# A change to a kernel

A Trainium2 kernel in Tile. Each change is traced through the code before it is run; then its result is given, and at the end why.

## The inputs

From the reference program:

~~~python
D_MODEL = 1024
BATCH = 1
SEQ = 256
DEPTH = 2
N_HEADS = 8
KV_HEADS = 2
GROUP = N_HEADS // KV_HEADS
HEAD_DIM = 64
Q_DIM = N_HEADS * HEAD_DIM
KV_DIM = KV_HEADS * HEAD_DIM
WINDOW = 128
BLOCK = 128
NUM_BUCKETS = 32
MAX_DISTANCE = 128
CONV_DIM = 512
CONV_WIDTH = 31
N_BRANCHES = 2
GATE_DIM = N_BRANCHES * D_MODEL
IN_DIM = Q_DIM + 2 * KV_DIM + 2 * CONV_DIM + GATE_DIM
D_FF = 2816
PLE_DIM = 256
NEG_INF = -1e9
kernel_name = "hybrid_gated_swa_conformer_encoder"
_drawn_inputs = setup_inputs
def setup_inputs(seed: int = 0) -> dict:
    key = jax.random.key(seed)
    ks = jax.random.split(key, 26)
    f32 = jnp.float32
    def w(k, shape, fan_in):
        return jax.random.normal(k, shape, f32) * (fan_in ** -0.5)
    def gain(k, shape):
        return 1.0 + 0.02 * jax.random.normal(k, shape, f32)
    L, D = DEPTH, D_MODEL
    return {
        "x": jax.random.normal(ks[0], (BATCH, SEQ, D), f32),
        "p": jax.random.normal(ks[1], (DEPTH, BATCH, SEQ, PLE_DIM), f32),
        "rel_bias": 0.1 * jax.random.normal(ks[2], (NUM_BUCKETS, N_HEADS), f32),
        "norm_ffn1": gain(ks[3], (L, D)),
        "w_ffn1_in": w(ks[4], (L, D, 2 * D_FF), D),
        "w_ffn1_out": w(ks[5], (L, D_FF, D), D_FF),
        "norm_mix": gain(ks[6], (L, D)),
        "w_in": w(ks[7], (L, D, IN_DIM), D),
        "q_norm": gain(ks[8], (L, HEAD_DIM)),
        "k_norm": gain(ks[9], (L, HEAD_DIM)),
        "sink": 0.5 * jax.random.normal(ks[10], (L, N_HEADS), f32),
        "conv_w": w(ks[11], (L, CONV_WIDTH, CONV_DIM), CONV_WIDTH),
        "conv_b": 0.02 * jax.random.normal(ks[12], (L, CONV_DIM), f32),
        "conv_ln_g": gain(ks[13], (L, CONV_DIM)),
        "conv_ln_b": 0.02 * jax.random.normal(ks[14], (L, CONV_DIM), f32),
        "w_attn_out": w(ks[15], (L, Q_DIM, D), Q_DIM),
        "w_conv_out": w(ks[16], (L, CONV_DIM, D), CONV_DIM),
        "w_o": w(ks[17], (L, D, D), D),
        "norm_ffn2": gain(ks[18], (L, D)),
        "w_ffn2_in": w(ks[19], (L, D, 2 * D_FF), D),
        "w_ffn2_out": w(ks[20], (L, D_FF, D), D_FF),
        "norm_pe": gain(ks[21], (L, D)),
        "w_pe_gate": w(ks[22], (L, D, D), D),
        "w_pe_proj": w(ks[23], (L, PLE_DIM, D), PLE_DIM),
    }
def setup_inputs(seed=0):
    import zlib
    import numpy as np
    out = dict(_drawn_inputs(seed))
    spreads = {}
    factors = {'rel_bias': 8.0,
     'norm_ffn1': 5.686,
     'norm_mix': 6.101,
     'q_norm': 8.0,
     'k_norm': 8.0,
     'sink': 8.0,
     'conv_b': 14.215,
     'conv_ln_g': 18.909,
     'conv_ln_b': 24.563,
     'norm_ffn2': 6.232,
     'norm_pe': 64.0}
    for name, (base, spread) in spreads.items():
        noise = np.random.default_rng([zlib.crc32(name.encode()), seed]).standard_normal(out[name].shape)
        drawn = base * np.exp(spread * noise) if base else spread * noise
        out[name] = __import__('jax').numpy.asarray(drawn.astype(out[name].dtype))
    for name, factor in factors.items():
        out[name] = (out[name] * factor).astype(out[name].dtype)
    return out
~~~

## The kernel

This version passes the check below. Parts that the changes do not touch are left out, as marked.

~~~python
import math
from contextlib import ExitStack
import concourse.bass as bass
import concourse.tile as tile
from concourse import mybir
from concourse.masks import make_identity
from concourse._compat import with_exitstack
F32 = mybir.dt.float32
F32R = mybir.dt.float32r
AF = mybir.ActivationFunctionType
ALU = mybir.AluOpType
AX = mybir.AxisListType
P = 128
T = 256
NT = T // P
D = 1024
KD = D // P
L = 2
FF = 2816
KF = FF // P
HD = 64
QD = 512
CD = 512
KC = CD // P
TAPS = 31
PAD = TAPS // 2
GROUP = 4
NH = 8
PLE = 256
NREL = 512
NEG = -1e9
N = 512
LOOK = 6
# ... lines 34 to 40 stand in the diff
    def __init__(self, tc, raw_pool, w_pool):
        self.tc, self.nc = tc, tc.nc
        self.raw_pool, self.w_pool = raw_pool, w_pool
        self.units, self.specs = [], []
        self.raw, self.ready, self.held, self.hooks = {}, {}, {}, []
        self.next_load = self.next_prep = self.next_get = 0
        self.rest, self.pin, self.lag = 0, None, 0
# ... lines 48 to 61 left out
    def prep_upto(self, i):
        nc = self.nc
        while self.next_prep <= min(i, len(self.specs) - 1):
# ... lines 65 to 68 left out
            lo = self.w_pool.tile([P, 2 * N], F32R, name="w_lo")
            hv = hi[:, : k * n].rearrange("p (k n) -> p k n", n=n)
            lv = lo[:, : k * n].rearrange("p (k n) -> p k n", n=n)
            for u, k0, s0, d0, w in pieces:
                src = self.raw[u][:, k0 : k0 + k, s0 : s0 + w]
                parts = (
# ... lines 75 to 88 left out
    def later(self, n, fn):
        self.hooks.append((self.next_get + n - 1, fn))
    def finish(self):
        for _, fn in self.hooks:
            fn()
        self.hooks = []
# ... lines 95 to 97 left out
        self.hooks = [h for h in self.hooks if h[0] > i]
        for fn in due:
# ... lines 100 to 107 left out
def encoder_kernel(ctx: ExitStack, tc: tile.TileContext, a: dict, out: bass.AP):
    nc = tc.nc
    PS = bass.MemoryType.PSUM
    const = ctx.enter_context(tc.tile_pool(name="const", bufs=1))
    raw_pool = ctx.enter_context(tc.tile_pool(name="raw_pool", bufs=RAW_BUFS))
    w_pool = ctx.enter_context(tc.tile_pool(name="w_pool", bufs=W_BUFS))
    xp = ctx.enter_context(tc.tile_pool(name="xp", bufs=1))
    tmp = ctx.enter_context(tc.tile_pool(name="tmp", bufs=2))
    dram = ctx.enter_context(tc.tile_pool(name="dram", bufs=1, space=bass.MemoryType.DRAM))
    accp = ctx.enter_context(tc.tile_pool(name="accp", bufs=3, space=PS))
    trp = ctx.enter_context(tc.tile_pool(name="trp", bufs=2, space=PS))
    def acc_tile(name):
        return accp.tile([P, NT, N], F32, name=name, tag="acc")
    def tr_tile(name):
        return trp.tile([P, N], F32, name=name, tag="tr")
    def tok(t):
        return slice(t * P, (t + 1) * P)
    def cols(c):
        return slice(c * N, (c + 1) * N)
    ident = const.tile([P, P], F32, name="ident")
# ... lines 128 to 143 stand in the diff
            if name in ("q_norm", "k_norm"):
                for hf in range(2):
                    load(tile_[r0 : r0 + L, hf * HD : (hf + 1) * HD], a[name])
                r0 += L
                continue
# ... lines 149 to 163 stand in the diff
    def rows_of(w, k0, k, c0, n):
        return w[k0 * P : (k0 + k) * P, c0 : c0 + n].rearrange("(k p) n -> p k n", p=P)
    def block(w, k0, k, c0):
        u = ws.unit(k, N, [(whole, rows_of(w, k0, k, c0, N))])
        for i in range(0, k, 2):
# ... lines 169 to 175 stand in the diff
            ])
            for i in range(0, k, 2):
                ws.spec(2, N, [(u, i, 0, 0, N)])
    def ffn_specs(w_in, w_out, quick=False):
        for j in range(KF // 2):
            twin(w_in, j * 256, FF + j * 256, quick and j == 0)
        for c in range(2):
            for k0 in range(0, KF, 4):
                block(w_out, k0, min(4, KF - k0), c * N)
    def mix_specs(l):
# ... lines 186 to 197 stand in the diff
                block(w, k0, 4, g0 + c * N)
        w = a["w_attn_out"][l]
        for c in range(2):
            src = w[:, cols(c)].rearrange("(v c p) n -> v p c n", v=2, p=HD)
            u = ws.unit(KC, N, [
                (lambda v: v[0:HD], src[0]),
                (lambda v: v[HD : 2 * HD], src[1]),
            ])
            for i in range(0, KC, 2):
                ws.spec(2, N, [(u, i, 0, 0, N)])
        for c in range(2):
            block(a["w_conv_out"][l], 0, KC, c * N)
        for c in range(2):
            for k0 in (0, 4):
# ... lines 212 to 227 stand in the diff
    nc.gpsimd.memset(eps5, 1e-5)
    def pcol(name, l, k):
        c0, n = col[name]
        return par[:, c0 + l * n + k : c0 + l * n + k + 1]
    def parts(pool, k, name, **kw):
        return (
            pool.tile([P, k, T], F32R, name=name + "h", **{n: (v + "h" if n == "tag" else v) for n, v in kw.items()}),
            pool.tile([P, k, T], F32R, name=name + "l", **{n: (v + "l" if n == "tag" else v) for n, v in kw.items()}),
        )
    def mm3(ps, x, kx, t, w, k, first, last):
        (xh, xl), (wh, wl) = x, w
        xh, xl = xh[:, kx, tok(t)], xl[:, kx, tok(t)]
        nc.tensor.matmul(ps, xh, wh[:, k, :], start=first, stop=False)
        nc.tensor.matmul(ps, xh, wl[:, k, :], start=False, stop=False)
        nc.tensor.matmul(ps, xl, wh[:, k, :], start=False, stop=last)
    pending = []
# ... lines 244 to 252 stand in the diff
                held.append((w, done, k))
            else:
                for i in range(k):
                    for t in range(NT):
                        mm3(acc[:, t, :n], x, done + i, t, w, i, done + i == 0, done + i == n_k - 1)
            if done == 0:
                flush()
            done += k
        for t in range(NT):
            for w, k0, k in held:
                for i in range(k):
                    mm3(acc[:, t, :n], x, k0 + i, t, w, i, k0 + i == 0, k0 + i == n_k - 1)
            if held and after:
                after(t)
    def split(dst, src):
# ... lines 268 to 299 stand in the diff
            nc.gpsimd.tensor_scalar(out=m, in0=m, scalar1=1e-6, scalar2=None, op0=ALU.add)
            self.r = tmp.tile([P, NT], F32, name="r_x")
            nc.scalar.activation(out=self.r, in_=m, func=AF.Sqrt)
            nc.vector.reciprocal(out=self.r, in_=self.r)
            newton(self.r, m, NT)
            self.eps = tmp.tile([P, NT], F32, name="eps_x")
# ... lines 306 to 330 stand in the diff
            load(cw_ld[:, l, :], a["conv_w"][l].rearrange("t (c p) -> (t c) p", p=P))
        onehot = hp.tile([33, NREL], F32, name="onehot")
        load(onehot, a["onehot"])
        rb = const.tile([33, NH], F32, name="rb")
        nc.gpsimd.memset(rb[32:33, :], NEG)
        load(rb[0:32, :], a["rel_bias"])
        sink = const.tile([P, L * NH], F32, name="sink")
        load(sink, a["sink"].rearrange("l h -> (l h)").partition_broadcast(P))
# ... lines 339 to 345 stand in the diff
        for l in range(L):
            ps = tr_tile("ps_cw")
            nc.tensor.transpose(ps[:, : TAPS * KC], cw_ld[:, l, :], ident[: TAPS * KC, : TAPS * KC])
            nc.scalar.copy(out=cw[:, l].rearrange("p t c -> p (t c)"), in_=ps[:, : TAPS * KC])
        late["cw"] = cw
        kg = const.tile([P, L], F32, name="kg")
        cq, ck = col["q_norm"][0], col["k_norm"][0]
        nc.vector.scalar_tensor_tensor(
            out=kg, in0=par[:, cq : cq + L], scalar=HD ** -0.5, in1=par[:, ck : ck + L], op0=ALU.mult, op1=ALU.mult
        )
        late["kg"] = kg
        ps = tr_tile("ps_rb")
# ... lines 358 to 371 stand in the diff
            def evac():
                hh = tmp.tile([P, NT, 256], F32, name="hh")
                for t in range(NT):
                    sg = tmp.tile([P, 256], F32, name="sg")
                    nc.scalar.activation(out=sg, in_=acc[:, t, :256], func=AF.Silu, scale=x.rt(t))
                    nc.vector.scalar_tensor_tensor(
                        out=hh[:, t, :], in0=acc[:, t, 256:], scalar=x.rt(t), in1=sg, op0=ALU.mult, op1=ALU.mult
                    )
                def turn_h():
                    ps = tr_tile("ps_h").rearrange("p (f t) -> p f t", f=2)
                    for f in range(2):
                        for t in range(NT):
# ... lines 384 to 390 stand in the diff
                hooks[j]()
            gate_up(j)
        nm = nxt()
        def add(t, c, acc):
            xs = x_tok[:, t, cols(c)]
            nc.vector.scalar_tensor_tensor(out=xs, in0=acc[:, t, :], scalar=0.5, in1=xs, op0=ALU.mult, op1=ALU.add)
        return update(nm, KF, h, add, DOWN_TAIL)
    def update(nm, n_k, x, add, tail):
        turns = []
# ... lines 400 to 413 left out
    def mix(l, st, nxt):
        u = st.x
        cw, kg, bias, sink = (late[n] for n in ("cw", "kg", "bias", "sink"))
        with tc.tile_pool(name="mix_pool", bufs=1) as mp:
            cpad = mp.tile([P, KC, T + 2 * PAD], F32, name="cpad", tag="cpad")
            nc.gpsimd.memset(cpad[:, :, 0:PAD], 0.0)
            nc.gpsimd.memset(cpad[:, :, PAD + T :], 0.0)
            y = mp.tile([P, KC, T], F32, name="y")
            background = tc.cur_priority + BACKGROUND
            ws.lag = WEIGHTS_LAG
# ... lines 424 to 430 stand in the diff
                else:
                    nc.vector.scalar_tensor_tensor(
                        out=y[:, i, :], in0=src, scalar=w, in1=y[:, i, :], op0=ALU.mult, op1=ALU.add
                    )
            def conv_in(i):
                acc = acc_tile("ps_c")
                def evac():
                    cc = tmp.tile([P, NT, 256], F32, name="hh")
                    for t in range(NT):
                        sg = tmp.tile([P, 256], F32, name="sg")
# ... lines 441 to 444 left out
                    def turn_c():
                        ps = tr_tile("ps_ct").rearrange("p (f t) -> p f t", f=2)
# ... lines 447 to 451 left out
                        for t in range(TAPS):
                            for f in range(2):
                                tc.cur_priority = background + KC * t + i + f
                                tap(i + f, t)
                        tc.cur_priority = p0
                    ws.later(1, turn_c)
                chunk(acc, KD, u)
                pending.append(evac)
            conv_in(0)
            vt = mp.tile([P, 2, P], F32, name="vt")
            kn = mp.tile([P, 2, P], F32, name="kn")
            kT = mp.tile([P, T], F32, name="kT")
            def head_norms(ps, heads):
                n = 2 * heads
                ms = tmp.tile([P, n], F32, name="ms", tag=f"ms{n}", bufs=1)
                r = tmp.tile([P, n], F32, name="rh", tag=f"rh{n}", bufs=1)
                for t in range(2):
# ... lines 469 to 474 left out
                for t in range(2):
                    s = slice(t * heads, (t + 1) * heads)
                    nc.gpsimd.tensor_scalar(
                        out=ms[:, s], in0=ms[:, s], scalar1=st.eps[:, t : t + 1], scalar2=None, op0=ALU.add
                    )
                nc.scalar.activation(out=r, in_=ms, func=AF.Sqrt)
# ... lines 481 to 508 stand in the diff
                acc = acc_tile("ps_q")
                def evac():
                    rq = head_norms(acc, NH)
                    for t in range(2):
                        for h in range(NH):
                            nc.scalar.activation(
                                out=qn[:, t, h % GROUP, h // GROUP, :], in_=acc[:, t, h * HD : (h + 1) * HD],
                                func=AF.Copy, scale=rq[:, t * NH + h : t * NH + h + 1],
                            )
                    ws.later(4, turn_q)
                def turn_q():
                    for c in range(0, GROUP, 2):
                        pt = tr_tile("ps_qt").rearrange("p (c t) -> p c t", c=2)
                        for i in range(2):
                            for t in range(2):
# ... lines 524 to 533 stand in the diff
            )
            sc = {}
            o_ps = {}
            def scores(qb, v):
                ps = acc_tile("ps_s").rearrange("p b (c k) -> p (b c) k", c=2)
# ... lines 539 to 547 left out
                nm = tmp.tile([P, GROUP], F32, name="nm")
                for c in range(GROUP):
                    hd = l * NH + v * GROUP + c
                    nc.vector.tensor_tensor_reduce(
                        out=s[:, c, :], in0=ps[:, c, :], in1=bias[:, v * GROUP + c, off : off + T],
                        scale=1.0, scalar=sink[:, hd : hd + 1], op0=ALU.add, op1=ALU.max,
# ... lines 554 to 571 left out
            def attend(qb, v):
                s = sc.pop((qb, v))
                ps = acc_tile("ps_pt").rearrange("p b (c q) -> p b c q", c=GROUP)
                for b in range(2):
                    for c in range(GROUP):
                        nc.tensor.transpose(ps[:, b, c, :], s[:, c, b * P : (b + 1) * P], ident)
                pT = mp.tile([P, 2, GROUP * P], F32, name="pTs", tag="pTs", bufs=2)
                nc.scalar.copy(out=pT, in_=ps.rearrange("p b c q -> p b (c q)"))
                sc[qb, v] = pT
            def gather(qb, v):
                pT = sc.pop((qb, v))
                if v == 0:
                    o_ps[qb] = tr_tile("ps_o")
                for b in range(2):
                    nc.tensor.matmul(
                        o_ps[qb][v * HD : (v + 1) * HD, :],
                        vt[:, b, v * HD : (v + 1) * HD], pT[:, b, :],
                        start=b == 0, stop=b == 1,
# ... lines 590 to 605 stand in the diff
                def evac():
                    for t in range(NT):
                        nc.scalar.activation(out=g[:, t, cols(c)], in_=acc[:, t, :], func=AF.Copy, scale=st.rt(t))
                chunk(acc, KD, u)
                pending.append(evac)
# ... lines 611 to 616 left out
            def attn_out(c):
                acc = acc_tile("ps_ao")
                def evac():
                    for t in range(NT):
                        gs = g[:, t, cols(c)]
# ... lines 622 to 665 stand in the diff
                [mp.tile([P, KC, T], F32R, name=f"ym_l{i}", tag="pTs", bufs=2) for i in range(2)],
            )
            class Halves:
                def __init__(self, tiles):
                    self.tiles = tiles
                def __getitem__(self, key):
                    p, k, t = key
                    return self.tiles[k // KC][p, k % KC, t]
            turns = []
            def merge(t, c, acc):
                gs = g[:, t, cols(2 + c)]
# ... lines 677 to 683 stand in the diff
            for c in range(2):
                acc = acc_tile("ps_co")
                chunk(acc, KC, yp, 2 if c else 0, after=lambda t: urgent(t, 1, acc))
                if c == 0:
                    pending.append(lambda acc=acc: [merge(t, 0, acc) for t in range(NT)])
# ... lines 689 to 691 left out
            def add(t, c, acc):
                xs = x_tok[:, t, cols(c)]
                nc.vector.tensor_tensor(out=xs, in0=acc[:, t, :], in1=xs, op=ALU.add)
            ws.lag = 0
            return update(nxt(), KD, (Halves(ym[0]), Halves(ym[1])), add, 2)
    def embed(l, st, nxt):
        pl = late.pop("pT")
# ... lines 699 to 730 stand in the diff
            return None
        turns.pop(0)()
        ws.later(2, turns.pop(0))
        nm.finish()
        return nm
    def embed_load(l):
        p_ld = tmp.tile([P, 2, PLE], F32, name="p_ld", tag="hh")
        tc.keep_in_program_order(nc.sync.dma_start(p_ld, a["p"][l, 0].rearrange("(t p) e -> p t e", p=P)))
        late["p_ld"] = p_ld
    def embed_input(hp):
        p_ld = late.pop("p_ld")
        pT = parts(hp, 2, "pT")
        ps = tr_tile("ps_pl").rearrange("p (e t) -> p e t", t=T)
        for e in range(2):
            for t in range(2):
                nc.tensor.transpose(ps[:, e, tok(t)], p_ld[:, t, e * P : (e + 1) * P], ident)
        split(pT, ps)
# ... lines 748 to 767 stand in the diff
    rel = np.arange(NREL) - 255
    n = np.abs(rel)
    nf = np.maximum(n, 1).astype(np.float32)
    large = 8 + (np.log(nf / np.float32(8)) / np.float32(math.log(16)) * np.float32(8)).astype(np.int32)
    bucket = np.where(rel > 0, 16, 0) + np.where(n < 8, n, np.minimum(large, 15))
# ... lines 773 to 795 left out
~~~

## The check

Each version is built for the chip and then run in the instruction-level simulator with its race detector on. The run must end, and the outputs must be finite and agree with the reference within bounds. A version can fail by a data race, a semaphore race, a deadlock, NaN or inf, wrong values, a read of memory that it has not written, or a refusal by the build. The simulator fills memory that was never written with NaN and refuses most reads of bytes that still belong to an earlier tile. Tile gives a tile its slot at its first write; tiles of one tag take their slots in the order in which the code first writes them, while other ready work may be reordered; a deadlock over slots is found when the kernel is built.

## Change 1, to the kernel above

~~~diff
--- before.py
+++ after.py
@@ -34,7 +34,7 @@
 RAW_BUFS = 4
 BACKGROUND = 800
 WEIGHTS_LAG = 100
-ATTN = 7
+ATTN = 5
 W_BUFS = 7
 DOWN_TAIL = 3
 class Weights:
@@ -128,16 +128,11 @@
     make_identity(nc, ident)
     x_tok = xp.tile([P, NT, D], F32, name="x_tok")
     xv = a["x"][0].rearrange("(t p) d -> p t d", p=P)
-    gains = {}
-    def load_gain(key, row, queue):
-        g = xp.tile([P, D], F32, name="gain", tag="gain")
-        tc.keep_in_program_order(queue.dma_start(g, row.partition_broadcast(P)))
-        gains[key] = g
-    nc.sync.dma_start(x_tok[:, 0, :], xv[:, 0, :])
-    load_gain(("norm_ffn1", 0), a["norm_ffn1"][0], nc.scalar)
-    nc.sync.dma_start(x_tok[:, 1, :], xv[:, 1, :])
+    for i in range(4):
+        q = slice(i * 256, (i + 1) * 256)
+        nc.scalar.dma_start(x_tok[:, :, q], xv[:, :, q])
     col = {}
-    par = const.tile([P, 32], F32, name="par")
+    par = const.tile([P, 96], F32, name="par")
     def load_params(tile_, rows, load):
         r0 = 0
         for name in rows:
@@ -149,15 +144,18 @@
             n = a[name].shape[1] // P
             load(tile_[r0 : r0 + L * n, :], a[name].rearrange("l (k p) -> (l k) p", p=P))
             r0 += L * n
-    def place_params(tile_, rows):
+    def place_params(tile_, rows, c0):
         r0 = 0
         for name in rows:
             n = 1 if name in ("q_norm", "k_norm") else a[name].shape[1] // P
-            col[name] = (r0, n)
+            col[name] = (c0 + r0, n)
             r0 += L * n
         ps = tr_tile("ps_par")
         nc.tensor.transpose(ps[:, :r0], tile_[:r0, :], ident[:r0, :r0])
-        nc.scalar.copy(out=par[:, :r0], in_=ps[:, :r0])
+        nc.scalar.copy(out=par[:, c0 : c0 + r0], in_=ps[:, :r0])
+        return c0 + r0
+    rows_first = const.tile([L * KD, P], F32, name="rows_first")
+    load_params(rows_first, ("norm_ffn1",), nc.sync.dma_start)
     ws = Weights(tc, raw_pool, w_pool)
     def whole(v):
         return v
@@ -169,7 +167,7 @@
             ws.spec(2, N, [(u, i, 0, 0, N)])
     def twin(w, c0, c1, quick=False):
         h = N // 2
-        for k0, k in ((0, 2), (2, 2), (4, 4)) if quick else ((0, 4), (4, 4)):
+        for k0, k in ((0, 2), (2, 2), (4, 2), (6, 2)) if quick else ((0, 4), (4, 4)):
             u = ws.unit(k, N, [
                 (lambda v: v[:, :, :h], rows_of(w, k0, k, c0, h)),
                 (lambda v: v[:, :, h:], rows_of(w, k0, k, c1, h)),
@@ -186,12 +184,12 @@
         w = a["w_in"][l]
         c0 = QD + 2 * P
         twin(w, c0, c0 + CD)
+        for k0 in (0, 4):
+            block(w, k0, 4, 0)
+        twin(w, c0 + 256, c0 + CD + 256)
         ukv = ws.unit(KD, 256, [(whole, rows_of(w, 0, KD, QD, 256))])
         for i in range(2):
             ws.spec(KC, 256, [(ukv, i * KC, 0, 0, 256)])
-        for k0 in (0, 4):
-            block(w, k0, 4, 0)
-        twin(w, c0 + 256, c0 + CD + 256)
         g0 = QD + 2 * P + 2 * CD
         for c in range(4):
             for k0 in (0, 4):
@@ -212,16 +210,14 @@
                 block(a["w_o"][l], k0, 4, c * N)
     def pe_specs(l):
         for c in range(2):
-            block(a["w_pe_proj"][l], 0, 2, c * N)
             for k0 in (0, 4):
                 block(a["w_pe_gate"][l], k0, 4, c * N)
+            block(a["w_pe_proj"][l], 0, 2, c * N)
     for l in range(L):
         ffn_specs(a["w_ffn1_in"][l], a["w_ffn1_out"][l], quick=l == 0)
         mix_specs(l)
         ffn_specs(a["w_ffn2_in"][l], a["w_ffn2_out"][l])
         pe_specs(l)
-    ones_c = const.tile([P, P], F32, name="ones_c")
-    nc.gpsimd.memset(ones_c, 1.0 / CD)
     eps6 = const.tile([P, 1], F32, name="eps6")
     nc.gpsimd.memset(eps6, 1e-6)
     eps5 = const.tile([P, 1], F32, name="eps5")
@@ -244,9 +240,11 @@
     def flush():
         while pending:
             pending.pop(0)()
-    def chunk(acc, n_k, x, tail=0, n=N, after=None):
+    def chunk(acc, n_k, x, tail=0, n=N, after=None, before=None):
         done, held = 0, []
         while done < n_k:
+            if before:
+                before(done)
             w = ws.get()
             k = w[0].shape[1]
             if n_k - done <= 2 * tail:
@@ -268,32 +266,49 @@
         hi, lo = dst
         nc.scalar.copy(out=hi, in_=src)
         nc.vector.tensor_tensor(out=lo, in0=src, in1=hi.bitcast(F32), op=ALU.subtract)
-    def turn(x, k0, t, src):
-        ps = tr_tile("ps_x").rearrange("p (f q) -> p f q", q=P)
-        for f in range(4):
-            nc.tensor.transpose(ps[:, f, :], src[:, f * P : (f + 1) * P], ident)
-        split([h[:, k0 : k0 + 4, tok(t)] for h in x], ps)
+    def turn(x, k0, ts, src, gain=None):
+        n = 4 // len(ts)
+        ps = tr_tile("ps_x")
+        v = ps.rearrange("p (f q) -> p f q", f=n)
+        for f in range(n):
+            for i, t in enumerate(ts):
+                nc.tensor.transpose(
+                    v[:, f, i * P : (i + 1) * P], src[:, t, (k0 + f) * P : (k0 + f + 1) * P], ident
+                )
+        if gain is not None:
+            name, l = gain
+            c = col[name][0] + l * KD + k0
+            xg = tmp.tile([P, N], F32, name="xg", tag="row", bufs=3)
+            xv_ = xg.rearrange("p (f q) -> p f q", f=n)
+            g_ = par[:, c : c + n].unsqueeze(2).broadcast_to([P, n, N // n])
+            nc.vector.tensor_tensor(out=xv_, in0=v, in1=g_, op=ALU.mult)
+            v = xv_
+        q = slice(ts[0] * P, (ts[-1] + 1) * P)
+        split([h[:, k0 : k0 + n, q] for h in x], v)
     def newton(r, v, n):
         t = tmp.tile([P, n], F32, name="nwt", tag=f"nwt{n}")
         nc.gpsimd.tensor_tensor(out=t, in0=r, in1=r, op=ALU.mult)
         nc.gpsimd.tensor_tensor(out=t, in0=t, in1=v, op=ALU.mult)
         nc.gpsimd.tensor_scalar(out=t, in0=t, scalar1=-0.5, scalar2=1.5, op0=ALU.mult, op1=ALU.add)
         nc.gpsimd.tensor_tensor(out=r, in0=r, in1=t, op=ALU.mult)
+    def with_urgency(fn):
+        with tc.high_priority(offset=300):
+            fn()
     def table(func):
         tc.keep_in_program_order(nc.scalar.preload_act_table(func))
     class Norm:
         def __init__(self, x, gain):
-            self.x, self.gain = x, gains.pop(gain)
+            self.x, self.gain = x, gain
             self.ss = tmp.tile([P, NT, 2], F32, name="ss")
-        def scale(self, t, c):
-            xg = tmp.tile([P, N], F32, name="xg", tag="row", bufs=3)
-            nc.vector.tensor_tensor(out=xg, in0=x_tok[:, t, cols(c)], in1=self.gain[:, cols(c)], op=ALU.mult)
+        def square(self, t, c):
             junk = tmp.tile([P, N], F32, name="sqj", tag="row", bufs=3)
             nc.scalar.activation(
                 out=junk, in_=x_tok[:, t, cols(c)], func=AF.Square, scale=D ** -0.5,
                 accum_out=self.ss[:, t, c : c + 1],
             )
-            return lambda: turn(self.x, c * KC, t, xg)
+        def scale(self, t, c):
+            self.square(t, c)
+            return lambda: turn(self.x, c * KC, [t], x_tok, self.gain)
         def finish(self):
             m = tmp.tile([P, NT], F32, name="ms_x")
             nc.gpsimd.tensor_tensor(out=m, in0=self.ss[:, :, 0], in1=self.ss[:, :, 1], op=ALU.add)
@@ -306,25 +321,23 @@
             nc.gpsimd.tensor_scalar(out=self.eps, in0=m, scalar1=1e-6, scalar2=None, op0=ALU.mult)
         def rt(self, t):
             return self.r[:, t : t + 1]
-    def residual(nm, evac):
-        def after(c, acc):
-            def fn(t):
-                with tc.high_priority(offset=200):
-                    evac(t, c, acc)
-                    return nm.scale(t, c)
-            return fn
-        return after
     cur = Norm(parts(xp, KD, "x0", tag="xa"), ("norm_ffn1", 0))
-    for t in range(NT):
-        for c in range(2):
-            cur.scale(t, c)()
-    cur.finish()
+    n_par = place_params(rows_first, ("norm_ffn1",), 0)
+    def first(done):
+        turn(cur.x, done, [0, 1], x_tok, cur.gain)
+        ws.rest = max(0, LOOK - 1 - done // 2)
+        if done == KD - 2:
+            for t in range(NT):
+                for c in range(2):
+                    cur.square(t, c)
+            cur.finish()
+            ws.rest = 0
     late = {}
-    rows_late = ("conv_b", "conv_ln_g", "conv_ln_b", "q_norm", "k_norm")
+    rows_late = ("norm_mix", "norm_ffn2", "norm_pe", "conv_b", "conv_ln_g", "conv_ln_b", "q_norm", "k_norm")
     def late_loads(hp):
         def load(dst, src):
             tc.keep_in_program_order(nc.sync.dma_start(dst, src))
-        rows = hp.tile([32, P], F32, name="rows_late")
+        rows = hp.tile([80, P], F32, name="rows_late")
         load_params(rows, rows_late, load)
         cw_ld = hp.tile([TAPS * KC, L, P], F32, name="cw_ld")
         for l in range(L):
@@ -339,7 +352,7 @@
         late["sink"] = sink
         late["ld"] = rows, cw_ld, onehot, rb
     def late_params():
-        place_params(late["ld"][0], rows_late)
+        place_params(late["ld"][0], rows_late, n_par)
     def late_tables(hp):
         rows, cw_ld, onehot, rb = late.pop("ld")
         cw = const.tile([P, L, TAPS, KC], F32, name="cw")
@@ -358,14 +371,18 @@
         nc.tensor.matmul(ps[:NH, :NREL], rb, onehot, start=True, stop=True)
         tb = hp.tile([NH, NREL], F32, name="tb")
         nc.vector.tensor_copy(tb, ps[:NH, :NREL])
-        tb_d = dram.tile([P, NH, NREL], F32, name="tb_d")
-        nc.gpsimd.dma_start(tb_d.rearrange("q h m -> h q m"), tb.unsqueeze(1).broadcast_to([NH, P, NREL]))
+        late["tb"] = tb
+    def late_write():
+        tb_d = dram.tile([NH, NREL], F32, name="tb_d")
+        tc.keep_in_program_order(nc.sync.dma_start(tb_d, late.pop("tb")))
+        late["tb_d"] = tb_d
+    def late_bias():
         bias = const.tile([P, NH, 3 * P], F32, name="bias")
-        base = tb_d[:, :, :]
-        skew = bass.AP(base.tensor, base.offset + P - 1, [[NH * NREL - 1, P], [NREL, NH], [1, 3 * P]])
-        nc.gpsimd.dma_start(bias, skew)
+        base = late.pop("tb_d")[:, :]
+        skew = bass.AP(base.tensor, base.offset, [[1, P], [NREL, NH], [1, 3 * P]])
+        tc.keep_in_program_order(nc.sync.dma_start(bias, skew))
         late["bias"] = bias
-    def ffn(hp, l, x, nxt, hooks):
+    def ffn(hp, l, x, nxt, hooks, start=None):
         h = parts(hp, KF, "h")
         def gate_up(j):
             acc = acc_tile("ps_gu")
@@ -384,7 +401,7 @@
                             nc.tensor.transpose(ps[:, f, tok(t)], hh[:, t, f * P : (f + 1) * P], ident)
                     split([p[:, 2 * j : 2 * j + 2, :] for p in h], ps)
                 ws.later(2, turn_h)
-            chunk(acc, KD, x.x)
+            chunk(acc, KD, x.x, before=start if j == 0 else None)
             pending.append(evac)
         for j in range(KF // 2):
             if j in hooks:
@@ -424,7 +441,16 @@
             def tap(i, t):
                 src = cpad[:, i, t : t + T]
                 w = cw[:, l, t, i : i + 1]
-                if t == 0:
+                if i == 0:
+                    if t == 0:
+                        nc.gpsimd.tensor_scalar(
+                            out=y[:, i, :], in0=src, scalar1=w, scalar2=pcol("conv_b", l, i), op0=ALU.mult, op1=ALU.add
+                        )
+                        return
+                    part = tmp.tile([P, T], F32, name="part")
+                    nc.gpsimd.tensor_scalar(out=part, in0=src, scalar1=w, scalar2=None, op0=ALU.mult)
+                    nc.gpsimd.tensor_tensor(out=y[:, i, :], in0=part, in1=y[:, i, :], op=ALU.add)
+                elif t == 0:
                     nc.vector.tensor_scalar(
                         out=y[:, i, :], in0=src, scalar1=w, scalar2=pcol("conv_b", l, i), op0=ALU.mult, op1=ALU.add
                     )
@@ -481,28 +507,6 @@
                 nc.vector.reciprocal(out=r, in_=r)
                 newton(r, ms, n)
                 return r
-            def keys_values():
-                acc = acc_tile("ps_kv")
-                def evac():
-                    for t in range(2):
-                        nc.scalar.activation(out=vt[:, t, :], in_=acc[:, t, P : 2 * P], func=AF.Copy, scale=st.rt(t))
-                    rk = head_norms(acc, 2)
-                    for t in range(2):
-                        for h in range(2):
-                            s = slice(h * HD, (h + 1) * HD)
-                            nc.scalar.activation(
-                                out=kn[:, t, s], in_=acc[:, t, s], func=AF.Copy,
-                                scale=rk[:, 2 * t + h : 2 * t + h + 1],
-                            )
-                    ws.later(5, turn_k)
-                def turn_k():
-                    pt = tr_tile("ps_kt")
-                    for t in range(2):
-                        nc.tensor.transpose(pt[:, t * P : (t + 1) * P], kn[:, t, :], ident)
-                    nc.scalar.activation(out=kT, in_=pt[:, :T], func=AF.Copy, scale=kg[:, l : l + 1])
-                chunk(acc, KD, u, n=256)
-                pending.append(evac)
-            keys_values()
             qn = mp.tile([P, 2, GROUP, 2, HD], F32, name="qn", tag="sqq")
             qT = mp.tile([P, GROUP, T], F32, name="qT", tag="qT")
             def queries():
@@ -524,10 +528,36 @@
                                 nc.tensor.transpose(
                                     pt[:, i, t * P : (t + 1) * P], qn[:, t, c + i].rearrange("p v d -> p (v d)"), ident
                                 )
-                        nc.scalar.copy(out=qT[:, c : c + 2, :], in_=pt)
+                        nc.scalar.copy(
+                            out=qT[:, c : c + 2, :].rearrange("p c (t q) -> p (c t) q", q=P),
+                            in_=pt.rearrange("p c (t q) -> p (c t) q", q=P)[:, :, ::-1],
+                        )
                 chunk(acc, KD, u)
                 pending.append(evac)
             queries()
+            conv_in(2)
+            def keys_values():
+                acc = acc_tile("ps_kv")
+                def evac():
+                    for t in range(2):
+                        nc.scalar.activation(out=vt[:, t, :], in_=acc[:, t, P : 2 * P], func=AF.Copy, scale=st.rt(t))
+                    rk = head_norms(acc, 2)
+                    for t in range(2):
+                        for h in range(2):
+                            s = slice(h * HD, (h + 1) * HD)
+                            nc.scalar.activation(
+                                out=kn[:, t, s], in_=acc[:, t, s], func=AF.Copy,
+                                scale=rk[:, 2 * t + h : 2 * t + h + 1],
+                            )
+                    ws.later(3, turn_k)
+                def turn_k():
+                    pt = tr_tile("ps_kt")
+                    for t in range(2):
+                        nc.tensor.transpose(pt[:, t * P : (t + 1) * P], kn[:, t, :], ident)
+                    nc.scalar.activation(out=kT, in_=pt[:, :T], func=AF.Copy, scale=kg[:, l : l + 1])
+                chunk(acc, KD, u, n=256)
+                pending.append(evac)
+            keys_values()
             o = (
                 mp.tile([P, GROUP, T], F32R, name="o_h"),
                 mp.tile([P, GROUP, T], F32R, name="o_l"),
@@ -590,16 +620,15 @@
                     )
                 if v == 1:
                     ov = o_ps.pop(qb).rearrange("p (c q) -> p c q", c=GROUP)
-                    split([p[:, :, tok(qb)] for p in o], ov)
+                    split([p[:, :, tok(qb)] for p in o], ov[:, :, ::-1])
             for at, fn in (
                 (0, lambda: scores(0, 0)), (1, lambda: scores(0, 1)),
                 (3, lambda: attend(0, 0)), (4, lambda: scores(1, 0)), (5, lambda: attend(0, 1)),
                 (5, lambda: gather(0, 0)), (6, lambda: scores(1, 1)), (7, lambda: gather(0, 1)),
-                (8, lambda: attend(1, 0)), (10, lambda: attend(1, 1)), (10, lambda: gather(1, 0)),
-                (12, lambda: gather(1, 1)),
+                (8, lambda: attend(1, 0)), (9, lambda: attend(1, 1)), (10, lambda: gather(1, 0)),
+                (11, lambda: gather(1, 1)),
             ):
                 ws.later(at + ATTN, fn)
-            conv_in(2)
             g = mp.tile([P, NT, 4 * N], F32, name="g")
             def gates(c):
                 acc = acc_tile("ps_g")
@@ -622,44 +651,44 @@
                         nc.vector.tensor_tensor(out=gs, in0=acc[:, t, :], in1=gs, op=ALU.mult)
                 chunk(acc, KC, o)
                 pending.append(evac)
-            ysq = mp.tile([P, KC, T], F32, name="ysq", tag="sqq")
             yp = (
                 mp.tile([P, KC, T], F32R, name="y_h", tag="sqq"),
                 mp.tile([P, KC, T], F32R, name="y_l", tag="qT"),
             )
-            def two(r):
-                return r.unsqueeze(1).broadcast_to([P, 2, T])
-            def ln_mean():
-                ps = tr_tile("ps_mu")
-                for i in range(KC):
-                    nc.tensor.matmul(ps[:, :T], ones_c, y[:, i, :], start=i == 0, stop=i == KC - 1)
+            yn = mp.tile([P, NT, N], F32, name="yn", tag="pTs", bufs=2)
+            def ln_by_token():
+                for t in range(NT):
+                    ps = tr_tile("ps_yt")
+                    for i in range(KC):
+                        nc.tensor.transpose(ps[:, i * P : (i + 1) * P], y[:, i, tok(t)], ident)
+                    six = tmp.tile([P, 6], F32, name="six")
+                    nc.vector.bn_stats(out=six, in_=ps)
+                    mv = tmp.tile([P, 2], F32, name="mv")
+                    nc.vector.bn_aggr(out=mv, in_=six)
+                    rs = tmp.tile([P, 1], F32, name="rs")
+                    nc.scalar.activation(out=rs, in_=mv[:, 1:2], func=AF.Sqrt, bias=eps5)
+                    nc.vector.reciprocal(out=rs, in_=rs)
+                    nc.vector.tensor_scalar(
+                        out=yn[:, t, :], in0=ps, scalar1=mv[:, 0:1], scalar2=rs, op0=ALU.subtract, op1=ALU.mult
+                    )
+                table(AF.Silu)
+            def ln_by_channel():
                 for i in range(0, KC, 2):
-                    nc.vector.tensor_tensor(
-                        out=y[:, i : i + 2, :], in0=y[:, i : i + 2, :], in1=two(ps[:, :T]), op=ALU.subtract
-                    )
-                    nc.scalar.activation(out=ysq[:, i : i + 2, :], in_=y[:, i : i + 2, :], func=AF.Square)
-            def ln_scale():
-                ps = tr_tile("ps_var")
-                for i in range(KC):
-                    nc.tensor.matmul(ps[:, :T], ones_c, ysq[:, i, :], start=i == 0, stop=i == KC - 1)
-                sd = tmp.tile([P, T], F32, name="sd", tag="sg")
-                nc.scalar.activation(out=sd, in_=ps[:, :T], func=AF.Sqrt, bias=eps5)
-                rs = tmp.tile([P, T], F32, name="rs", tag="sg")
-                nc.vector.reciprocal(out=rs, in_=sd)
-                table(AF.Silu)
-                for i in range(0, KC, 2):
-                    nc.vector.tensor_tensor(out=y[:, i : i + 2, :], in0=y[:, i : i + 2, :], in1=two(rs), op=ALU.mult)
-                    for j in range(i, i + 2):
+                    ps = tr_tile("ps_yc").rearrange("p (f t) -> p f t", f=2)
+                    for f in range(2):
+                        for t in range(NT):
+                            nc.tensor.transpose(ps[:, f, tok(t)], yn[:, t, (i + f) * P : (i + f + 1) * P], ident)
+                    for f in range(2):
                         nc.scalar.activation(
-                            out=y[:, j, :], in_=y[:, j, :], func=AF.Silu,
-                            scale=pcol("conv_ln_g", l, j), bias=pcol("conv_ln_b", l, j),
+                            out=y[:, i + f, :], in_=ps[:, f, :], func=AF.Silu,
+                            scale=pcol("conv_ln_g", l, i + f), bias=pcol("conv_ln_b", l, i + f),
                         )
                     split([p[:, i : i + 2, :] for p in yp], y[:, i : i + 2, :])
             attn_out(0)
             squash(0)
             squash(2)
-            ln_mean()
-            ws.later(2, ln_scale)
+            with_urgency(ln_by_token)
+            ws.later(2, lambda: with_urgency(ln_by_channel))
             attn_out(1)
             ym = (
                 [mp.tile([P, KC, T], F32R, name=f"ym_h{i}", tag="s", bufs=2) for i in range(2)],
@@ -677,7 +706,7 @@
                 gm = g[:, t, cols(c)]
                 nc.vector.tensor_tensor(out=gs, in0=acc[:, t, :], in1=gs, op=ALU.mult)
                 nc.vector.tensor_tensor(out=gm, in0=gm, in1=gs, op=ALU.add)
-                turns.append(lambda: turn((ym[0][c], ym[1][c]), 0, t, gm))
+                turns.append(lambda: turn((ym[0][c], ym[1][c]), 0, [t], g[:, :, cols(c)]))
             def urgent(t, c, acc):
                 with tc.high_priority(offset=300):
                     merge(t, c, acc)
@@ -699,32 +728,37 @@
         last = l == L - 1
         nm = None if last else nxt()
         turns = []
-        def finish(t, c, pp, acc, h=slice(0, N)):
+        sg = {}
+        def sigmoid(c, acc):
+            for t in range(NT):
+                sg[t, c] = tmp.tile([P, N], F32, name="sge", tag="hh")
+                nc.scalar.activation(out=sg[t, c], in_=acc[:, t, :], func=AF.Sigmoid, scale=st.rt(t))
+        def finish(t, c, pp, h=slice(0, N)):
             xs = x_tok[:, t, c * N + h.start : c * N + h.stop]
-            n = h.stop - h.start
-            sg = tmp.tile([P, N], F32, name="sge", tag="row", bufs=3)
-            nc.scalar.activation(out=sg[:, :n], in_=acc[:, t, h], func=AF.Sigmoid, scale=st.rt(t))
-            nc.vector.tensor_tensor(out=sg[:, :n], in0=pp[:, t, h], in1=sg[:, :n], op=ALU.mult)
-            nc.vector.tensor_tensor(out=xs, in0=sg[:, :n], in1=xs, op=ALU.add)
+            s_ = sg[t, c][:, h]
+            nc.vector.tensor_tensor(out=s_, in0=pp[:, t, h], in1=s_, op=ALU.mult)
+            nc.vector.tensor_tensor(out=xs, in0=s_, in1=xs, op=ALU.add)
             if last:
                 lo = c * N + h.start
-                nc.sync.dma_start(out[0, tok(t), lo : lo + n], xs)
+                nc.sync.dma_start(out[0, tok(t), lo : lo + h.stop - h.start], xs)
             else:
                 turns.append(nm.scale(t, c))
-        def urgent(t, pp, acc):
+        def urgent(t, pp):
             with tc.high_priority(offset=300):
                 if last and t == NT - 1:
                     for i in range(2):
-                        finish(t, 1, pp, acc, slice(i * N // 2, (i + 1) * N // 2))
+                        finish(t, 1, pp, slice(i * N // 2, (i + 1) * N // 2))
                 else:
-                    finish(t, 1, pp, acc)
+                    finish(t, 1, pp)
         for c in range(2):
+            acc = acc_tile("ps_pe")
+            chunk(acc, KD, st.x)
+            with tc.high_priority(offset=200):
+                sigmoid(c, acc)
             pp = acc_tile("ps_pp")
-            chunk(pp, 2, pl)
-            acc = acc_tile("ps_pe")
-            chunk(acc, KD, st.x, 4 if c else 0, after=lambda t: urgent(t, pp, acc))
+            chunk(pp, 2, pl, 1 if c else 0, after=lambda t: urgent(t, pp))
             if c == 0:
-                pending.append(lambda pp=pp, acc=acc: [finish(t, 0, pp, acc) for t in range(NT)])
+                pending.append(lambda pp=pp: [finish(t, 0, pp) for t in range(NT)])
                 if not last:
                     ws.later(3, lambda: [turns.pop(0)() for _ in range(2)])
         if last:
@@ -748,20 +782,18 @@
         late["pT"] = pT
     for l in range(L):
         with tc.tile_pool(name="ffn1_pool", bufs=1) as hp:
-            hooks = {1: lambda: late_loads(hp), 3: late_params, 4: lambda: late_tables(hp)} if l == 0 else {}
-            hooks[2] = lambda: load_gain(("norm_mix", l), a["norm_mix"][l], nc.gpsimd)
-            cur = ffn(hp, l, cur, lambda: Norm(parts(xp, KD, f"xm{l}", tag="xa"), ("norm_mix", l)), hooks)
-        load_gain(("norm_ffn2", l), a["norm_ffn2"][l], nc.gpsimd)
+            hooks = {
+                1: lambda: late_loads(hp), 3: late_params, 4: lambda: late_tables(hp), 5: late_write, 7: late_bias
+            } if l == 0 else {}
+            cur = ffn(
+                hp, l, cur, lambda: Norm(parts(xp, KD, f"xm{l}", tag="xa"), ("norm_mix", l)), hooks,
+                first if l == 0 else None,
+            )
         cur = mix(l, cur, lambda: Norm(parts(xp, KD, f"xf{l}", tag="xa"), ("norm_ffn2", l)))
         with tc.tile_pool(name="ffn2_pool", bufs=1) as hp:
             xe = parts(hp, KD, "xe")
-            hooks = {
-                0: lambda: embed_load(l), 2: lambda: embed_input(hp),
-                3: lambda: load_gain(("norm_pe", l), a["norm_pe"][l], nc.gpsimd),
-            }
+            hooks = {0: lambda: embed_load(l), 2: lambda: embed_input(hp)}
             cur = ffn(hp, l, cur, lambda: Norm(xe, ("norm_pe", l)), hooks)
-            if l + 1 < L:
-                load_gain(("norm_ffn1", l + 1), a["norm_ffn1"][l + 1], nc.gpsimd)
             cur = embed(l, cur, lambda: Norm(parts(xp, KD, f"xn{l}", tag="xa"), ("norm_ffn1", l + 1)))
 def rel_onehot():
     import numpy as np
~~~

### Trace

1. The diff, in order.
- `ATTN` 7→5.
- `x_tok` is loaded in four column quarters; the `gain` tiles go.
- `par` grows to 96 columns. `place_params` takes `c0`; `rows_first` is new.
- The quick `twin` has four units of 2. The spec order in `mix_specs` and `pe_specs` changes; `ones_c` goes.
- `chunk` gets `before`. `turn` takes a list `ts` and a gain. `Norm` squares only; `residual` goes; `first` is new.
- The bias table becomes `[NH, NREL]` in DRAM with a plain sliding read. `qT` and `ov` are reversed.
- `tap` for channel chunk 0 moves to GpSimd with tag `part`.
- `keys_values` moves after `conv_in(2)`; attention hooks shift.
- The layer norm goes by token (`bn_stats`, `yn` in tag `pTs`). `sge` moves to tag `hh`; embed runs the gate before the projection.

2. Parameters. `rows_first` has 16 rows, so `n_par` = 16. Late rows: 3·16 + 3·8 + 2 + 2 = 76, within 80. Columns end at 16+76 = 92, within 96. The column of `norm_mix`, layer 1, k 4 is 16+8+4, and `turn` forms `col[name][0] + l * KD + k0`, the same number. The first late gain that `turn` reads is needed at the end of the first ffn, and `late_params` runs at hook 3. Every reader finds a written column.

3. First chunk. Does `before(done)` write what the matmuls read? The quick units give `done` = 0, 2, 4, 6. With `ts` = [0, 1], n = 2, and `v` is [P, 2, 256]. At done 0 it transposes x columns 0:256, the first quarter, and fills `h[:, 0:2, 0:256]`. At 6 it fills k 6:8, then squares and calls `cur.finish()`. `evac` reads `x.rt(t)` only when flushed in j = 1, so `r` exists. `ws.rest` runs 5, 4, 3, then 0; the lines of `get` that use it are left out, and nothing printed contradicts it.

4. Delayed transposes. Formerly `xg` held a copy; now `turn` reads `x_tok` later. Can `x_tok` change between? `scale(t, c)` follows the last add to that slice, and the next writer is the end of the next block, after a full chunk. In `merge`, `g[:, :, cols(c)]` with t and k0 = 0 selects the old `gm`. The gain broadcast is [P, 4, 128] or [P, 2, 256], matching `v`; one PSUM input only.

5. Bias reversal. Old element: offset 127 + p·(NH·NREL − 1), so row p of head h reads tb[h, 127 − p + m]. New: tb[h, p + m], which is the old row 127 − p. The highest index is 127+383 = 510, below 512. `qT` reverses q inside each 128 block, so score row p is query 127 − p, matching. Softmax is per row and the sink is per head. `attend` and `gather` carry the reversed order to `ov`, and `ov[:, :, ::-1]` undoes it once. Key order and `vt` are untouched. The DRAM write and skewed read keep the tile's tensor as in the old handle, on the sync queue. The Trainium skill says two DMAs on one queue are not ordered by it; the ordering comes from Tile's dependence on `tb_d`. `tb` is copied at hook 4, written out at 5, read at 7.

6. Weight order. Specs: twin (4 gets), q block (4), twin (4), kv (2), gates. Calls: `conv_in(0)`, `queries`, `conv_in(2)`, `keys_values`, `gates`. They agree. In embed: gate 4 gets, projection 1, twice; calls agree.

7. Attention hooks. Let G be the first gates get. The kv evacuation is flushed after get G, so `later(3)` gives G+1+2 = G+3. `scores(0,0)` is registered with next_get = G, at G+4. kT is therefore written first. `turn_q`: flushed after the first conv get C, it lands at C+4 < G = C+6. The rest: scores 4, 5, 8, 10; attend 7, 9, 12, 13; gather 9, 11, 14, 15. The gates take gets 0 to 15, and `attn_out(0)` starts at 16. So is `o` complete? Yes, one get earlier.

8. Slots. Tag `s`, 2 buffers: s(1,0) at 8 follows attend(0,0) at 7; s(1,1) at 10 follows attend(0,1) at 9. Tag `pTs`: 12 follows gather 9, 13 follows gather 11. `acc`, 3 slots: at get 4 the order is gates 0, scores, gates 1, which fills three, and then the evacuation of gates 0 is emitted; at 8 and 12 one gates tile is open. `ps_o` holds one `tr` slot over 9–11 and 14–15, leaving one. No tile of these tags waits for a release emitted after it.

9. Layer norm. `ln_by_token` follows `attn_out(0)`, next_get = 18. `yn` takes the `pTs` slot freed by gather 14. `ln_by_channel` lands at get 19, inside `attn_out(1)` (18, 19); the conv chunk reads `yp` from 20. `ym_l1` needs the `yn` slot, released by those transposes. `y_h` replaces `qn` and `y_l` replaces `qT`, whose last reader is scores at 10. `bn_stats` over 512 gives mean and variance; `eps5` is the Sqrt bias; gain and bias apply per channel partition. `yn` [P, 2, 512] is 4 KiB, like the pT tiles. Values match the old formula.

10. GpSimd taps. `y[:, 0]`, `cpad`, `cw` and `par` are all SBUF, which GpSimd may touch. t = 0 writes y with the bias and returns; t = 1 to 30 form `part` and add. Two `part` slots alternate in code order on one engine. The skill's warning about Q7 cores concerns other partitions; these ops stay within a partition, and Tile supplies waits.

11. Embed. `sigmoid(0)` fills both `hh` slots; `finish(t, 0)` is flushed in the c = 1 gate chunk at done 0, before `sigmoid(1)` asks for them. The c = 1 projection has 2 − 0 ≤ 2·1, so it is held, then per t its matmuls start at k0+i = 0 and `urgent` follows. `turns` holds two entries when `later(3)` fires at the third get of the gate chunk. The delayed last turn of x (the pattern `later(2)`) arrives at the second get, before k 4 is read.

12. Space and names. The 4 KiB gain and `ones_c` go; `part` adds 2 KiB and small tiles little. `ones_c` and `ysq` have no printed reader left. Whether the left-out lines of `update` use `residual` cannot be seen; its returned turns would be dropped by `after(t)`, so it looks unused.

13. No fault follows from the printed lines. The riskiest access is the reversed query order against the new skewed bias, closed by `split([p[:, :, tok(qb)] for p in o], ov[:, :, ::-1])`; next is kT, ready at G+3 before G+4. A pass is forecast, with doubt left for negative-step patterns and the unseen use of `ws.rest`.

Verdict before the run: it passes the check (chance of passing: 83 in 100).

### Result

The version passed the check.

## Why change 1 passed

A near version read memory that it had not written, or went out of bounds:

~~~text
RuntimeError: Attempt to read data for sbuf tensor o_h_2139 (id: 356) accessed memory that's potentially conflicting with
  - hh_104 (line 230, id: 15)
~~~

From that version to this one (the hunks that bear on the fault; 4 others are left out):

~~~diff
--- before.py
+++ after.py
@@ -35,5 +35,5 @@
 BACKGROUND = 800
 WEIGHTS_LAG = 100
-ATTN = 7
+ATTN = 5
 W_BUFS = 7
 DOWN_TAIL = 3
@@ -626,6 +626,6 @@
                 (3, lambda: attend(0, 0)), (4, lambda: scores(1, 0)), (5, lambda: attend(0, 1)),
                 (5, lambda: gather(0, 0)), (6, lambda: scores(1, 1)), (7, lambda: gather(0, 1)),
-                (8, lambda: attend(1, 0)), (10, lambda: attend(1, 1)), (10, lambda: gather(1, 0)),
-                (12, lambda: gather(1, 1)),
+                (8, lambda: attend(1, 0)), (9, lambda: attend(1, 1)), (10, lambda: gather(1, 0)),
+                (11, lambda: gather(1, 1)),
             ):
                 ws.later(at + ATTN, fn)
~~~

The place that decides is the last write of `o`, in `gather(1, 1)`, against `attn_out(0)`, whose `chunk(acc, KC, o)` reads it. Let G be the first gates get. Hooks are registered just before the gates, and `self.next_get + n - 1` puts `later(n)` at G+n−1. Four gates chunks take 4 gets each, so `attn_out(0)` takes G+16 and G+17.

Here `(11, lambda: gather(1, 1))` with `ATTN = 5` gives G+15, one get before the reader.

In the near version `(12, lambda: gather(1, 1))` with `ATTN = 7` gives G+18. The `split` for query block 1 is then written in the program after both gets of `attn_out(0)`. Token block 1 of `o_h` is read while its bytes still belong to an `ffn1_pool` tile: `hh_104` is the `h` high half that `parts` names `name + "h"`. The message names the two tiles, not the reading instruction; that it is `attn_out(0)` is likely.

The old kernel carried the same ATTN and offset safely because `conv_in(2)` stood after the registration, adding 4 gets: with G as the first get after the registration, `attn_out(0)` began at G+20.

The order of write and read comes from the code's hook count, and the message fits it: Tile does not make a read wait for a write that the program issues later.

On a chip. No chip run of this version is shown, and a pass in the simulator leaves that open.

The trace in hindsight. The forecast was right. Step 7 decided it: gathers at 9, 11, 14, 15 and `attn_out(0)` from 16, which recounts correctly and is exactly the margin the near version lost. Step 13 ranked the reversed query order first, while the near run broke on that get margin. The pass settles for the simulator the doubts about negative-step patterns and the unseen use of `ws.rest` in step 3, and that the left-out body of `update` does not need the removed `residual`, a guess in step 12. Those two steps rested partly on left-out lines.

To carry over. When a chunk is moved across the point where delayed hooks are registered, recount the gets from that point to the first reader and check that the last hook writing its operand still fires before it.
